# A change to a kernel

A Trainium2 kernel in Tile. Each change is traced through the code before it is run; then its result is given, and at the end why.

## The inputs

From the reference program:

~~~python
D_MODEL = 2048
BATCH = 1
SEQ = 128
DEPTH = 2
DEC_BATCH = 1
DEC_SEQ = 512
PAST_LEN = 256
GRID_W = 64
HEAD_DIM = 128
Q_BLOCK = 128
WINDOW = 128
ROPE_THETA = 10000.0
EPS = 1e-6
NEG_INF = -1e30
N_EVEN = (DEPTH + 1) // 2
N_ODD = DEPTH // 2
MIX_W = D_MODEL
HALF_W = MIX_W // 2
A_HEADS = HALF_W // HEAD_DIM
A_KV = A_HEADS // 4
A_GROUP = A_HEADS // A_KV
A_W = A_HEADS * HEAD_DIM
A_KV_W = A_KV * HEAD_DIM
B_W = HALF_W
C_HEADS = HALF_W // (2 * HEAD_DIM)
C_V_DIM = 2 * HEAD_DIM
C_QK_W = 2 * C_HEADS * HEAD_DIM
C_W = C_HEADS * C_V_DIM
D_HEADS = HALF_W // HEAD_DIM
D_KV = D_HEADS // 4
D_GROUP = D_HEADS // D_KV
D_W = D_HEADS * HEAD_DIM
D_KV_W = D_KV * HEAD_DIM
EVEN_SPLIT = (A_W, A_KV_W, A_KV_W, A_W, B_W, B_W, B_W, B_W)
ODD_SPLIT = (C_QK_W, C_QK_W, C_W, C_W, D_W, D_KV_W, D_KV_W, D_W)
EVEN_IN = sum(EVEN_SPLIT)
ODD_IN = sum(ODD_SPLIT)
kernel_name = 'hybrid_diffusion_prefix_trunk_step'
~~~

The reference program's inputs, by name, type and shape:

~~~text
x_prompt: float32 [1, 128, 2048]
x_sample: float32 [1, 512, 2048]
cache_a_k: float32 [1, 1, 2, 256, 128]
cache_a_v: float32 [1, 1, 2, 256, 128]
cache_c_k: float32 [1, 1, 2, 4, 256, 128]
cache_c_v: float32 [1, 1, 4, 256, 256]
cache_d_k: float32 [1, 1, 2, 256, 128]
cache_d_v: float32 [1, 1, 2, 256, 128]
c: float32 [1, 2048]
c_ctx: float32 [2048]
norm_g: float32 [2, 2048]
ada_w: float32 [2, 2048, 6144]
ada_b: float32 [2, 6144]
ev_w_in: float32 [1, 2048, 6656]
ev_w_out: float32 [1, 2048, 2048]
a_q_norm: float32 [1, 128]
a_k_norm: float32 [1, 128]
a_sink: float32 [1, 8]
b_conv: float32 [1, 3, 1024]
od_w_in: float32 [1, 2048, 6656]
od_w_out: float32 [1, 2048, 2048]
c_q_norm: float32 [1, 128]
c_k_norm: float32 [1, 128]
c_lambda: float32 [1, 4, 128]
c_out_norm: float32 [1, 256]
d_q_norm: float32 [1, 128]
d_k_norm: float32 [1, 128]
~~~

## The kernel

This version passes the check below. Parts that the changes do not touch are left out, as marked.

~~~python
import math
from contextlib import ExitStack
import ml_dtypes
import numpy as np
import concourse.bass as bass
import concourse.tile as tile
from concourse import mybir
from concourse._compat import with_exitstack
F32 = mybir.dt.float32
F32R = mybir.dt.float32r
BF16 = mybir.dt.bfloat16
AF = mybir.ActivationFunctionType
ALU = mybir.AluOpType
AX = mybir.AxisListType
PSUM = bass.MemoryType.PSUM
DRAM = bass.MemoryType.DRAM
P = 128
D = 2048
KT = D // P
NS = 512
NP = 128
NT = NS + NP
HALF = NT // 2
CTX = 256
EPS = 1e-6
DONE = object()
LAM_INIT = 0.8 - 0.6 * math.exp(-0.3 * 1)
SCALE = P ** -0.5
SPLIT = slice(NS, NT)
EV = {n: o for n, o in zip(("q", "k", "v", "g", "u", "b", "c", "h"),
                           (0, 1024, 1280, 1536, 2560, 3584, 4608, 5632))}
OD = {n: o for n, o in zip(("cq", "ck", "cv", "cg", "dq", "dk", "dv", "dg"),
                           (0, 1024, 2048, 3072, 4096, 5120, 5376, 5632))}
P_BUFS = 4
W_BUFS = 4
TRANS = [0, 3, 4, 5]
GRACE = 3
RAW_AHEAD = 5
SPLIT_AHEAD = 3
N_FILL0 = 9
N_FILL1 = 13
FILL0 = 0.85
FILL1 = 1.2
FILL2 = 1.0
@with_exitstack
def trunk_kernel(ctx: ExitStack, tc: tile.TileContext, I: dict, O: dict):
    nc = tc.nc
    V, A, PE, G = nc.vector, nc.scalar, nc.tensor, nc.gpsimd
    const = ctx.enter_context(tc.tile_pool(name="const", bufs=1))
    hpool = ctx.enter_context(tc.tile_pool(name="h", bufs=1))
    wpool = ctx.enter_context(tc.tile_pool(name="w", bufs=W_BUFS))
    small = ctx.enter_context(tc.tile_pool(name="small", bufs=4))
    dram = ctx.enter_context(tc.tile_pool(name="scratch", bufs=1, space=DRAM))
    pproj = ctx.enter_context(tc.tile_pool(name="pproj", bufs=1, space=PSUM))
    pS = ctx.enter_context(tc.tile_pool(name="pS", bufs=1, space=PSUM))
    pT = ctx.enter_context(tc.tile_pool(name="pT", bufs=2, space=PSUM))
    def psT():
        return pT.tile([P, 512], F32, tag="T", name="T")
    def load_rows(dst, name):
        nc.sync.dma_start(dst, I[name][0].partition_broadcast(P))
    pools = {}
    def open_pool(name):
        pools[name] = tc.tile_pool(name=name, bufs=1, reuse_waits="tile")
        pools["cur"] = pools[name].__enter__()
    def close(name):
        pools.pop(name).__exit__(None, None, None)
    ident = const.tile([P, P], F32, name="ident")
    half = const.tile([P, 8], F32, name="half")
    V.memset(half, -0.5)
    sT = const.tile([P, KT, 32], F32, name="sT")
    V.memset(sT, 0.0)
    vec = const.tile([P, 160], F32, name="vec")
    open_pool("start")
    sp = pre = pools["cur"]
    rows_a = wpool.tile([P, P], F32, tag="raw", name="rows_a")
# ... lines 76 to 80 left out
    rows_b = wpool.tile([P, P], F32, tag="raw", name="rows_b")
# ... lines 82 to 86 left out
    ada_t = [pre.tile([P, 4096], F32, name=f"ada{i}") for i in range(2)]
    ada_sb = pre.tile([P, 512], F32, name="ada_sb")
    h_t = [pre.tile([P, NT], F32, name=f"ht{i}") for i in range(2)]
    th = wpool.tile([32, P], F32, tag="raw", name="th")
    A.activation(th, rows_a[0:32, :], AF.Tanh, scale=0.5)
    V.scalar_tensor_tensor(out=rows_a[0:32, :], in0=th, scalar=1.0, in1=rows_a[0:32, :],
                           op0=ALU.add, op1=ALU.mult)
# ... lines 94 to 102 left out
    ones = const.tile([P, 32], F32, name="ones")
    V.memset(ones, 1.0)
    mod = [const.tile([P, 48, 2], F32, name=f"mod{l}") for l in range(2)]
    gsc = [const.tile([P, KT, 2], F32, name=f"gsc{l}") for l in range(2)]
    hgt = [const.tile([P, KT, 2], F32, name=f"hgt{l}") for l in range(2)]
    def ada_done(l, cb, h=0, n=4):
        fs = slice(cb * 4 + 2 * h, cb * 4 + 2 * h + n)
        which, k0 = cb // 4, (cb % 4) * 4 + 2 * h
        ks = slice(k0, k0 + n)
        if which == 1:
            V.scalar_tensor_tensor(out=gsc[l][:, ks, :], in0=mod[l][:, fs, :], scalar=1.0,
                                   in1=norm_g[l][:, ks][:, :, None].to_broadcast([P, n, 2]),
                                   op0=ALU.add, op1=ALU.mult)
        elif which == 2:
            V.tensor_scalar(hgt[l][:, ks, :], mod[l][:, fs, :], 0.5, None, ALU.mult)
    def ada_src(l, cb, kt, n):
        return I["ada_w"][l, kt * P:(kt + n) * P, cb * 512:(cb + 1) * 512].rearrange("(k p) n -> p k n", p=P)
    def add_bias(l, cb, red, h=0, n=4):
        fs = slice(cb * 4 + 2 * h, cb * 4 + 2 * h + n)
        V.tensor_tensor(mod[l][:, fs, :], red, ada_b[l][:, fs][:, :, None].to_broadcast([P, n, 2]), op=ALU.add)
    def ada_on_pe(l, cb, h=0, n=4):
# ... lines 124 to 138 left out
        red = small.tile([P, n, 2], F32, tag="red", name="red", bufs=2)
# ... lines 140 to 143 left out
    def ada_on_dve(blocks, tags=("acc0", "acc1", "adaw", "adaw", "adaw", "ada_sb2")):
        wt = tags[2:5]
        bufs = 3 if wt[0] == wt[1] else 1
        for l, cb in blocks:
            ap = pools["cur"]
            acc = [ap.tile([P, 512], F32, tag=tags[c], name=f"acc{c}", bufs=1) for c in range(2)]
            for kt in range(KT):
                w = ap.tile([P, 512], F32, tag=wt[kt % 3], name="adaw", bufs=bufs)
                nc.sync.dma_start(w, ada_src(l, cb, kt, 1).rearrange("p k n -> p (k n)"))
                for c in range(2):
                    if kt == 0:
                        V.tensor_scalar(acc[c], w, sT[:, kt, c:c + 1], None, ALU.mult)
                    else:
                        V.scalar_tensor_tensor(out=acc[c], in0=w, scalar=sT[:, kt, c:c + 1], in1=acc[c],
                                               op0=ALU.mult, op1=ALU.add)
                yield
            s = psT()
            for g in range(4):
                c, h = g // 2, g % 2
                PE.matmul(s[32 * g:32 * g + 32, 0:256], ones, acc[c][:, h * 256:(h + 1) * 256],
                          start=True, stop=True, tile_position=(0, 32 * g))
            sb = ap.tile([P, 256], F32, tag=tags[5], name="ada_sb2", bufs=1)
            A.copy(sb, s[:, 0:256])
            t = psT()
            for j in range(2):
                PE.transpose(t[:, j * P:(j + 1) * P], sb[:, j * P:(j + 1) * P], ident)
            t = t[:, 0:256].rearrange("p (j c h x) -> p h j c x", j=2, c=2, h=2)
            for h in range(2):
                add_bias(l, cb, t[:, h, :, :, 0], h, 2)
            ada_done(l, cb)
            ready.add((l, cb))
            yield
    ready = set()
    def need(l, n, fill):
        while (l, 8 + n // 4) not in ready:
            next(fill)
    def split(hi, lo, x):
        A.activation(hi, x, AF.Copy)
        V.tensor_sub(lo, x, hi)
    hs = {}
    def new_h(k):
        t = hpool.tile([P, 2, NT], F32R, tag=f"h{k}", name=f"h{k}")
        hs[k] = t[:, 0, :], t[:, 1, :]
        return hs[k]
    def load_raw(w_ap, col, qd, js=(0, 4)):
        raw = wpool.tile([P, js[1] - js[0], P], F32, tag="raw", name="raw")
        nc.sync.dma_start(raw, w_ap[(qd * 4 + js[0]) * P:(qd * 4 + js[1]) * P, col:col + P]
                          .rearrange("(k p) n -> p k n", p=P))
        return raw
    def split_w(raw):
        wh = wpool.tile(raw.shape, F32R, tag="wh", name="wh")
        wl = wpool.tile(raw.shape, F32R, tag="wl", name="wl")
        split(wh, wl, raw)
        return wh, wl
    HV = ((0, slice(0, HALF)), (1, slice(HALF, NT)))
    def proj_q(pp, part, qd, pos, halves=HV, alone=False, js=(0, 4)):
        wh, wl = part
        for half_i, sl in halves:
            ps = pp[half_i][:, 0:HALF]
            for j in range(*js):
                hi, lo = hs[qd * 4 + j]
                i = j - js[0]
                PE.matmul(ps, wh[:, i, :], hi[:, sl], start=(j == js[0] if alone else (pos == 0 and j == 0)), stop=False)
                PE.matmul(ps, wh[:, i, :], lo[:, sl], start=False, stop=False)
                PE.matmul(ps, wl[:, i, :], hi[:, sl], start=False, stop=(j == js[1] - 1 if alone else (pos == 3 and j == 3)))
    def new_pp(i):
        if i == 2:
            t = pS.tile([P, 1024], F32, tag="S", name="Sp")
            return t[:, 0:512], t[:, 512:1024]
        return tuple(pproj.tile([P, 512], F32, tag=f"p{h}{i}", name=f"p{h}") for h in "ab")
    prep, attn = [], []
    def advance(queue, n):
        for g in queue[:n]:
            if next(g, DONE) is DONE:
                queue.remove(g)
    def drain(queue):
        while queue:
            advance(queue, 1)
    credit = [0.0]
    def slot(fill=None, rate=0.0):
        advance(prep, len(prep))
        advance(attn, 1)
        credit[0] += rate
        while credit[0] >= 1.0:
            next(fill, None)
            credit[0] -= 1.0
    def run_tiles(jobs, w_ap, make_h, fill=None, rate=0.0, ahead=None, order=(0, 1, 2, 3), before=None,
                  last=None, by_half=False, trans=[], grace=0, cut=None):
        if trans:
            lp = tc.tile_pool(name="lead", bufs=1, side="right")
            lead_pool = lp.__enter__()
            sums = {n: lead_pool.tile([P, NT], F32, name=f"sum{n}") for n in trans}
            held = [n for n in range(2 + len(trans)) if n not in trans]
            leads = [n for m in range(len(held) + 1) for n in trans[m:m + 1] + held[m:m + 1]]
            leads += trans[len(held) + 1:]
        else:
            leads, held, lp = list(range(min(3, len(jobs)))), [], None
        lead = len(leads)
        pps = {n: (sums[n][:, 0:HALF], sums[n][:, HALF:NT]) if n in trans
               else new_pp(1 + held.index(n) if trans else n) for n in leads}
        units = [(pos, qd, js) for pos, qd in enumerate(order) for js in (cut if cut and pos == 3 else [(0, 4)])]
        for ui, (pos, qd, js) in enumerate(units):
            parts = {n: split_w(load_raw(w_ap, jobs[n][0], qd, js)) for n in leads[:W_BUFS]}
            for hv in [HV[:1], HV[1:]] if by_half and pos == 0 else [HV]:
                for k in range(4 * qd + js[0], 4 * qd + js[1]):
                    make_h(k, hv) if by_half else make_h(k)
                for n in leads:
                    if ahead and n == leads[1] and ui + 1 < len(units):
                        ahead(*units[ui + 1][1:])
                    if n not in parts:
                        parts[n] = split_w(load_raw(w_ap, jobs[n][0], qd, js))
                    if n in trans:
                        pp = new_pp(0)
                        proj_q(pp, parts[n], qd, pos, alone=True, js=js)
                        for i, sl in HV:
                            if ui == 0:
                                A.copy(pps[n][i], pp[i][:, 0:HALF])
                            else:
                                V.tensor_add(pps[n][i], pps[n][i], pp[i][:, 0:HALF])
                    else:
                        proj_q(pps[n], parts[n], qd, pos, hv, js=js)
                    advance(attn, 1)
        quarters = [(col, qd) for col, _ in jobs[lead:] for qd in range(4)]
        raws, parts = {}, {}
        def run_ahead(t):
            for i in range(len(raws), min(t + RAW_AHEAD, len(quarters))):
                raws[i] = load_raw(w_ap, *quarters[i])
                j = len(parts)
                if j < t + SPLIT_AHEAD and j <= i:
                    parts[j] = split_w(raws[j])
            for j in range(len(parts), min(t + SPLIT_AHEAD, len(quarters))):
                parts[j] = split_w(raws[j])
        def begin(fn, pp):
            g = fn(pp)
            if g is not None:
                prep.append(g)
                advance(prep, 1)
        def settle():
            while pending:
                n = pending.pop(0)
                drain(prep)
                if before:
                    before(n)
                begin(jobs[n][1], pps[n])
            drain(prep)
        pending = list(range(lead))
        run_ahead(0)
        t = 0
        if before:
            settle()
        else:
            n = pending.pop(0)
            begin(jobs[n][1], pps[n])
        for i in range(lead, len(jobs)):
            fn = jobs[i][1]
            pp = new_pp((i - lead) % 2)
            split_last = last is not None and i == len(jobs) - 1
            for qd in range(4):
                proj_q(pp, parts[t], qd, qd, HV[:1] if split_last else HV)
                if before and qd == 0:
                    before(i)
                t += 1
                run_ahead(t)
                if pending and not prep:
                    n = pending.pop(0)
                    begin(jobs[n][1], pps[n])
                slot(fill, rate)
            if split_last:
                first = last(pp, 0)
                next(first)
                for qd in range(4):
                    proj_q(pp, parts[t - 4 + qd], qd, qd, HV[1:])
                    next(first, None)
                for _ in last(pp, 1):
                    pass
                return
            drain(prep)
            if i >= lead + grace and pending:
                settle()
            if lp and not pending and not prep:
                lp.__exit__(None, None, None)
                lp = None
            begin(fn, pp)
    def stage(ap, pp):
        s = ap.tile([P, NT], F32, tag="stg", name="stg", bufs=2)
        for i, sl in HV:
            A.copy(s[:, sl], pp[i][:, 0:HALF])
        return s
    def to_rows(src, sample):
        t = psT()
        for i, b in enumerate(range(4) if sample else (4,)):
            PE.transpose(t[:, i * P:(i + 1) * P], src(b), ident)
        return t if sample else t[:, 0:P]
    def cols_of(t):
        return lambda b: t[:, b * P:(b + 1) * P]
    def gate(ap, pp, dst):
        t = ap.tile([P, NT], F32, tag="stg", name="gt_t", bufs=2)
        for i, sl in HV:
            A.activation(t[:, sl], pp[i][:, 0:HALF], AF.Tanh, scale=0.5)
            V.scalar_tensor_tensor(out=dst[:, sl], in0=t[:, sl], scalar=1.0, in1=pp[i][:, 0:HALF],
                                   op0=ALU.add, op1=ALU.mult)
    def k_gen(ap, pp, tag, src, gain, new_out):
        raw = ap.tile([P, 2, P], F32, tag="ctxk", name="ctxk", bufs=1)
        nc.sync.dma_start(raw, src.rearrange("(c p) d -> p c d", p=P))
        x = stage(ap, pp)
        yield
        ss = small.tile([P, 5], F32, tag="ss", name="ss")
        kg = ap.tile([P, 5, P], F32, tag="rp", name="kg", bufs=3)
        junk = ap.tile([P, P], F32, tag="junk", name="junk", bufs=1)
        for sample in (True, False):
            t = to_rows(cols_of(x), sample)
            for i, b in enumerate(range(4) if sample else (4,)):
                A.activation(junk, t[:, i * P:(i + 1) * P], AF.Square, accum_out=ss[:, b:b + 1])
            if sample:
                V.tensor_mul(kg[:, 0:4, :], t.rearrange("p (b f) -> p b f", b=4),
                             gain[:, None, :].to_broadcast([P, 4, P]))
            else:
                V.tensor_mul(kg[:, 4, :], t, gain)
        r = small.tile([P, 5], F32, tag="r", name="r")
        V.tensor_scalar(ss, ss, 1.0 / P, EPS, ALU.mult, ALU.add)
        G.tensor_tensor(r, ss, half[:, 0:5], op=ALU.pow)
        V.tensor_mul(kg, kg, r[:, :, None].to_broadcast([P, 5, P]))
        nc.gpsimd.dma_start(new_out, kg[:, 4, :])
        m1 = ap.tile([P, 4, P], F32, tag="rp", name="m1", bufs=3)
        m2 = ap.tile([P, 4, P], F32, tag="rp", name="m2", bufs=3)
        x = kg[:, 0:4, :].rearrange("p b (a h f) -> p (b a) h f", a=2, h=2)
        y = m1.rearrange("p b (a h f) -> p (b a) h f", a=2, h=2)
        z = m2.rearrange("p b (a h f) -> p (b a) h f", a=2, h=2)
        V.tensor_mul(y, x, cosR[:, :, None, :].to_broadcast([P, 8, 2, 32]))
        V.scalar_tensor_tensor(out=z[:, :, 0, :], in0=x[:, :, 1, :], scalar=-1.0, in1=sinR,
                               op0=ALU.mult, op1=ALU.mult)
        V.tensor_mul(z[:, :, 1, :], x[:, :, 0, :], sinR)
        V.tensor_add(m1, m1, m2)
        yield
        yield
        drain(attn)
        hi, lo = (ap.tile([P, 896], F32R, tag=tag + t, name=tag + t) for t in "hl")
        st[tag] = (hi, lo)
        t = psT()
        for c in range(2):
            PE.transpose(t[:, c * P:(c + 1) * P], raw[:, c, :], ident)
        split(hi[:, 0:CTX], lo[:, 0:CTX], t[:, 0:CTX])
        t = to_rows(lambda b: m1[:, b, :], True)
        split(hi[:, CTX:CTX + NS], lo[:, CTX:CTX + NS], t)
        t = to_rows(lambda b: kg[:, b, :], False)
        split(hi[:, CTX + NS:CTX + NT], lo[:, CTX + NS:CTX + NT], t)
    def q_gen(ap, pp, tag, gain, then=None, wait=True):
        x = ap.tile([P, NT], F32, tag="stg", name="qx", bufs=2)
        sq = ap.tile([P, NT], F32, tag="stg", name="qsq", bufs=2)
# ... lines 393 to 395 left out
        sw = ap.tile([P, NS], F32, tag="rp", name="qsw", bufs=3)
# ... lines 397 to 399 left out
        m = ap.tile([P, NS], F32, tag="rp", name="qm", bufs=3)
# ... lines 401 to 407 left out
        sb = ap.tile([96, 256], F32, tag="qs", name="qs", bufs=1)
# ... lines 409 to 414 left out
        u = small.tile([P, 6], F32, tag="ss", name="u")
# ... lines 416 to 418 left out
        r6 = small.tile([P, 6], F32, tag="r" + tag, name="r" + tag, bufs=1)
        G.tensor_tensor(r6, u, half[:, 0:6], op=ALU.pow)
        r = [r6[:, c:c + 1] for c in (0, 3, 1, 4, 5)]
        hi, lo = (ap.tile([P, NT], F32R, tag=tag + t, name=tag + t) for t in "hl")
# ... lines 423 to 427 left out
    def ctx_v(ap, src, hi, lo, w):
        raw = ap.tile([P, 2, w], F32, tag="ctxv", name="ctxv", bufs=1)
        nc.sync.dma_start(raw, src.rearrange("(c p) d -> p c d", p=P))
        split(hi[:, 0:2, :], lo[:, 0:2, :], raw)
    def v_gen(ap, pp, src, new_out, w=P, j=0, then=None):
        x = stage(ap, pp)
        yield
        if j == 0:
            drain(attn)
            st["v"] = tuple(ap.tile([P, 7, w], F32R, tag=t, name=t) for t in ("vh", "vl"))
            ctx_v(ap, src, *st["v"], w)
        hi, lo = st["v"]
        cols = slice(j * P, (j + 1) * P)
        t = to_rows(cols_of(x), True)
        split(hi[:, 2:6, cols], lo[:, 2:6, cols], t.rearrange("p (b f) -> p b f", b=4))
        t = to_rows(cols_of(x), False)
        vp = ap.tile([P, P], F32, tag="vp", name="vp", bufs=1)
        V.tensor_copy(vp, t)
        split(hi[:, 6, cols], lo[:, 6, cols], vp)
        nc.gpsimd.dma_start(new_out, vp)
        if then:
            attn.append(then())
    def soft(ap, width, s, n, rsc, nsink=None, sink=None):
        nm = small.tile([P, 1], F32, tag="nm", name="nm")
        V.tensor_reduce(nm, s, axis=AX.X, op=ALU.max, negate=True)
        if sink is None:
            V.tensor_scalar(nm, nm, rsc, None, ALU.mult)
        else:
            V.tensor_scalar(nm, nm, rsc, nsink, ALU.mult, ALU.min)
        p = ap.tile([P, width], F32, tag="P", name="p", bufs=P_BUFS)
        l = small.tile([P, 1], F32, tag="l", name="l")
        A.activation(p[:, 0:n], s, AF.Exp, scale=rsc, bias=nm, accum_out=l)
        if sink is not None:
            es = small.tile([P, 1], F32, tag="es", name="es")
            A.activation(es, sink, AF.Exp, bias=nm)
            V.tensor_add(l, l, es)
        rl = small.tile([P, 1], F32, tag="rl", name="rl")
        V.reciprocal(rl, l)
        return p, rl, l
    def pt_group(ap, pieces):
        t = psT()
        n = len(pieces) * P
        for i, p in enumerate(pieces):
            PE.transpose(t[:, i * P:(i + 1) * P], p, ident)
        hi = ap.tile([P, 512], F32R, tag="pth", name="pth", bufs=2)
        lo = ap.tile([P, 512], F32R, tag="ptl", name="ptl", bufs=2)
        split(hi[:, 0:n], lo[:, 0:n], t[:, 0:n])
        return hi, lo
    def scores(q, blk, k, segs, masks=()):
        s = pS.tile([P, 1024], F32, tag="S", name="S")
        bs = slice(blk * P, (blk + 1) * P)
        for dst, k0, n in segs:
            ms = [(m, o) for m, o in masks if dst <= o < dst + n]
            d, ks = s[:, dst:dst + n], slice(k0, k0 + n)
            PE.matmul(d, q[0][:, bs], k[0][:, ks], start=True, stop=False)
            PE.matmul(d, q[0][:, bs], k[1][:, ks], start=False, stop=False)
            PE.matmul(d, q[1][:, bs], k[0][:, ks], start=False, stop=not ms)
            for i, (m, o) in enumerate(ms):
                PE.matmul(s[:, o:o + P], identb, m, start=False, stop=(i == len(ms) - 1))
        return s
    PROMPT_SEGS = [(0, CTX + NS - P, 2 * P)]
    DENSE_SEGS = [(128, 0, 384), (512, 384, 384)]
    def blk_plan(blk, banded):
        if blk == 4:
            return PROMPT_SEGS, (), P, 2 * P, [6]
        if not banded:
            return DENSE_SEGS, (), 128, 896, [0, 1, 2, 3, 4, 5]
        lo_b, hi_b = max(0, blk - 1), min(3, blk + 1)
# ... lines 496 to 503 left out
    def pair_gen(ap, width, k, banded, emit, done, sinks):
        v = st["v"]
        ps, pts, os = {}, {}, {}
        def plan(u):
            return blk_plan(u, banded)
        def groups(u, cs):
            last = len(plan(u)[4])
            for c0 in cs:
                if c0 < last:
                    pts[u, c0] = pt_group(ap, [p[:, c * P:(c + 1) * P] for c in range(c0, min(c0 + 2, last))
                                               for p in ps[u]])
        def weigh(u, cs):
            chunks = plan(u)[4]
            if u not in os:
                os[u] = psT()[:, 0:256]
            for c0 in cs:
                for i in range(c0, min(c0 + 2, len(chunks))):
                    c, js, pt = chunks[i], slice((i - c0) * 256, (i - c0) * 256 + 256), pts[u, c0]
                    PE.matmul(os[u], v[0][:, c, :], pt[0][:, js], start=(i == 0), stop=False)
                    PE.matmul(os[u], v[0][:, c, :], pt[1][:, js], start=False, stop=False)
                    PE.matmul(os[u], v[1][:, c, :], pt[0][:, js], start=False, stop=(i == len(chunks) - 1))
            if max(cs) + 2 >= len(chunks):
                emit(u, os.pop(u))
        def score(u, j):
            segs, masks, lo, hi, _ = plan(u)
            q = st[f"q{j}"]
            s = scores(q, u, k, segs, masks)
            p, rl, _ = soft(ap, width, s[:, lo:hi], hi - lo, q[2][u], *sinks[j])
            V.tensor_scalar(p[:, 0:hi - lo], p[:, 0:hi - lo], rl, None, ALU.mult)
            ps.setdefault(u, []).append(p)
# ... lines 534 to 549 left out
    CS = ((0, slice(0, HALF), slice(0, HALF), 0),
          (1, slice(HALF, NS), slice(0, NS - HALF), 0),
          (1, slice(NS, NT), slice(NS - HALF, HALF), 1))
    TOKS = ((slice(0, NS), 0), (SPLIT, 1))
    band = const.tile([P, 3, P], BF16, name="band")
    mask_lo, mask_hi, identb = (band[:, i, :] for i in range(3))
    tables = const.tile([P, 1536], F32, name="tables")
    cosR, sinR = (tables[:, o:o + 256].rearrange("p (b f) -> p b f", f=32) for o in (0, 256))
    cosT, sinT = tables[:, 512:1024], tables[:, 1024:1536]
    gain_rows = const.tile([P, 3, P], F32, name="gain_rows")
    gains = {n: vec[:, 154 + i:155 + i] for i, n in enumerate(("a_q_norm", "c_q_norm", "d_q_norm"))}
    gains.update({n: gain_rows[:, i, :] for i, n in enumerate(("a_k_norm", "c_k_norm", "d_k_norm"))})
    sink = const.tile([P, 8], F32, name="sink")
    nsink = const.tile([P, 8], F32, name="nsink")
    nlam = const.tile([P, 1], F32, name="nlam")
    ada_rest = [(0, cb) for cb in range(8, 12)] + [(1, cb) for cb in (4, 0, 5, 1, 6, 2, 7, 3, 8, 9, 10, 11)]
    fill0 = ada_on_dve(ada_rest[:N_FILL0], ("acc0", "acc1", "adaw", "adaw", "adaw", "z"))
    fill1 = ada_on_dve(ada_rest[N_FILL0:N_FILL1])
    fill2 = ada_on_dve(ada_rest[N_FILL1:], ("k0h", "k0l", "q0h", "q0l", "q1h", "k1h"))
    ydram = [dram.tile([P, NT], F32, name=f"yd{k}") for k in range(KT)]
    x0dram = [dram.tile([P, 4 * NT + 1], F32, name=f"x0d{g}") for g in range(4)]
    xdram = [dram.tile([P, NT], F32, name=f"xd{k}") for k in range(KT)]
    y = [None] * KT
    st = {}
    def save_y(*ks):
        for k in ks:
            nc.gpsimd.dma_start(ydram[k], y[k])
    def y_maker(tags, width, held=()):
        def make(k):
            if k in held:
                drain(attn)
                t = y[k]
            else:
                t = pools["cur"].tile([P, width], F32, tag=tags[k % len(tags)], name="yin", bufs=4 // len(tags))[:, 0:NT]
                nc.sync.dma_start(t, ydram[k])
            hi, lo = new_h(k)
            split(hi, lo, t)
        return make
    xTm = [sp.tile([P, 4 * NT + 1], F32, name=f"xT{g}") for g in range(4)]
    xT = [t[:, 0:4 * NT].rearrange("p (j t) -> p j t", j=4) for t in xTm]
    rx = sp.tile([P, 5], F32, name="rx")
    rows = tables[:, 0:NT]
    def x_load(b):
        src = I["x_sample"][0, b * P:(b + 1) * P, :] if b < 4 else I["x_prompt"][0]
        ts = []
        for g in range(2):
            ts.append(hpool.tile([P, 1024], F32, tag=f"h{15 - 2 * b - g}", name="xb"))
            nc.sync.dma_start(ts[g], src[:, g * 1024:(g + 1) * 1024])
        return ts
    def x_block(b, ts):
        s4 = small.tile([P, 2], F32, tag="s4", name="s4")
        for g in range(4):
            ta = psT()
            for j in range(4):
                o = g % 2 * 512 + j * P
                PE.transpose(ta[:, j * P:(j + 1) * P], ts[g // 2][:, o:o + P], ident)
            (A.copy if g == 3 else V.tensor_copy)(xT[g][:, :, b * P:(b + 1) * P],
                                                  ta.rearrange("p (j t) -> p j t", j=4))
            if g % 2 == 0:
                junk = pS.tile([P, 1024], F32, tag="S", name="sqj")
                A.activation(junk, ts[g // 2], AF.Square, accum_out=s4[:, g // 2:g // 2 + 1])
        ss = small.tile([P, 1], F32, tag="nm", name="ssx")
        V.tensor_reduce(ss, s4, axis=AX.X, op=ALU.add)
        V.tensor_scalar(ss, ss, 1.0 / D, EPS, ALU.mult, ALU.add)
        G.tensor_tensor(rx[:, b:b + 1], ss, half[:, 0:1], op=ALU.pow)
    def x_rows(bs):
        t = psT()
        for i, b in enumerate(bs):
            PE.matmul(t[:, i * P:(i + 1) * P], rx[:, b:b + 1].to_broadcast([P, P]), ident, start=True, stop=True)
        A.copy(rows[:, bs[0] * P:(bs[-1] + 1) * P], t[:, 0:len(bs) * P])
    def ada_group(g, js):
        for cb in (4 + g, g):
            ada_on_pe(0, cb, js[0] // 2, js[1] - js[0])
        if g == 3 and js[1] == 4:
            for i, n in enumerate(("a_k_norm", "c_k_norm", "d_k_norm")):
                load_rows(gain_rows[:, i, :], n)
            nc.sync.dma_start(band, I["k_band"])
            load_rows(sink, "a_sink")
    xs = [x_load(b) for b in range(5)]
    for b in range(5):
        x_block(b, xs[b])
    ada_on_pe(0, 4)
    x_rows((0, 1, 2, 3))
    x_rows((4,))
    ada_on_pe(0, 0)
    def h0_maker(k):
        x = xT[k // 4][:, k % 4, :]
        t = h_t[k % 2]
        for sl, c in TOKS:
            V.scalar_tensor_tensor(out=t[:, sl], in0=x[:, sl], scalar=gsc[0][:, k, c:c + 1], in1=rows[:, sl],
                                   op0=ALU.mult, op1=ALU.mult)
        hi, lo = new_h(k)
        for sl, c in TOKS:
            A.activation(hi[:, sl], t[:, sl], AF.Identity, bias=mod[0][:, k, c:c + 1])
            V.scalar_tensor_tensor(out=lo[:, sl], in0=t[:, sl], scalar=mod[0][:, k, c:c + 1], in1=hi[:, sl],
                                   op0=ALU.add, op1=ALU.subtract)
        for g in {4: (0,), 8: (1,), 12: (2,), 13: (3,)}.get(k, ()):
            V.tensor_copy(xTm[g][:, 4 * NT:], lo[:, 0:1])
            nc.gpsimd.dma_start(x0dram[g], xTm[g])
        if k == KT - 1:
            nc.sync.dma_start(tables, I["k_tables"])
            close("start")
            V.tensor_scalar(nsink, sink, -1.0, None, ALU.mult)
            open_pool("even")
    def k_job(tag, src, gain, new_out):
        return lambda pp: k_gen(pools["cur"], pp, tag, src, gains[gain], new_out)
    def v_job(src, new_out, *a):
        return lambda pp: v_gen(pools["cur"], pp, src, new_out, *a)
    def q_job(tag, gain, then=None):
        return lambda pp: q_gen(pools["cur"], pp, tag, gains[gain], then)
    def y_pair(i):
        t = pools["cur"].tile([P, 2, NT], F32, tag="y", name="y", bufs=2)
        y[i], y[i + 1] = t[:, 0, :], t[:, 1, :]
        return t
    gated = {}
    def gate_job(i):
        def f(pp):
            if i - i % 2 not in gated:
                gated[i - i % 2] = y_pair(i - i % 2)
            gate(pools["cur"], pp, y[i])
        return f
    def pair_then(width, kk, i, banded, gated):
        def then():
            t = gated[i] if i in gated else y_pair(i)
            def emit(blk, o):
                d, o = t[:, :, blk * P:(blk + 1) * P], o.rearrange("p (j q) -> p j q", j=2)
                if i in gated:
                    V.tensor_mul(d, o, d)
                else:
                    A.copy(d, o)
            def done():
                if i in gated:
                    save_y(i, i + 1)
            sinks = [(nsink[:, j:j + 1], sink[:, j:j + 1]) if banded else () for j in (i, i + 1)]
            return pair_gen(pools["cur"], width, st[kk], banded, emit, done, sinks)
        return then
    def late_gate_job(i, load=False):
        def f(pp):
            ap = pools["cur"]
            if i < 8:
                drain(attn)
            if load and i % 2 == 0:
                y_pair(i)
                for k in (i, i + 1):
                    nc.sync.dma_start(y[k], ydram[k])
            t = ap.tile([P, NT], F32, tag="stg", name="gt_t", bufs=2)
            g = ap.tile([P, NT], F32, tag="rp", name="gg", bufs=3)
            for j, sl in HV:
                A.activation(t[:, sl], pp[j][:, 0:HALF], AF.Tanh, scale=0.5)
                V.scalar_tensor_tensor(out=g[:, sl], in0=t[:, sl], scalar=1.0, in1=pp[j][:, 0:HALF],
                                       op0=ALU.add, op1=ALU.mult)
            V.tensor_mul(y[i], y[i], g)
            if not load:
                save_y(i)
        return f
    def u_job(pp):
        st["u"] = stage(pools["cur"], pp)
    def c_job(i):
        def f(pp):
            ap = pools["cur"]
            z = ap.tile([P, 644], F32, tag="z", name="z", bufs=1)
            for c in (0, 513, 514, 643):
                V.memset(z[:, c:c + 1], 0.0)
            u = st["u"]
            V.tensor_mul(z[:, 1:1 + HALF], pp[0][:, 0:HALF], u[:, 0:HALF])
            V.tensor_mul(z[:, 1 + HALF:1 + NS], pp[1][:, 0:NS - HALF], u[:, HALF:NS])
            V.tensor_mul(z[:, 515:643], pp[1][:, NS - HALF:HALF], u[:, SPLIT])
            t = ap.tile([P, 642], F32, tag="rp", name="cv", bufs=3)
            V.tensor_scalar(t, z[:, 0:642], conv_w[:, 0, i:i + 1], None, ALU.mult)
            for j in (1, 2):
                V.scalar_tensor_tensor(out=t, in0=z[:, j:j + 642], scalar=conv_w[:, j, i:i + 1], in1=t,
                                       op0=ALU.mult, op1=ALU.add)
            st["cv"] = t
        return f
    def b_job(i):
        def f(pp):
            if i % 2 == 0:
                y_pair(8 + i)
            t, d = st["cv"], y[8 + i]
            V.tensor_mul(d[:, 0:HALF], pp[0][:, 0:HALF], t[:, 0:HALF])
            V.tensor_mul(d[:, HALF:NS], pp[1][:, 0:NS - HALF], t[:, HALF:NS])
            V.tensor_mul(d[:, SPLIT], pp[1][:, NS - HALF:HALF], t[:, 514:642])
        return f
    jobs = []
    def b_tiles(i):
        for n, fn in (("u", u_job), ("c", c_job(i)), ("b", b_job(i)), ("h", late_gate_job(8 + i))):
            jobs.append((EV[n] + i * P, fn))
    for i in range(4):
        kv, h = i // 2, 2 * i
        if i % 2 == 0:
            jobs.append((EV["k"] + kv * P, k_job("k0", I["cache_a_k"][0, 0, kv], "a_k_norm", O["new_a_k"][0, 0, kv])))
            jobs.append((EV["v"] + kv * P, v_job(I["cache_a_v"][0, 0, kv], O["new_a_v"][0, 0, kv])))
        jobs.append((EV["q"] + h * P, q_job("q0", "a_q_norm")))
        jobs.append((EV["q"] + (h + 1) * P, q_job("q1", "a_q_norm", pair_then(640, "k0", h, True, gated))))
        b_tiles(i)
        for j in (h, h + 1):
            jobs.append((EV["g"] + j * P, late_gate_job(j) if i else gate_job(j)))
    for i in range(4, 8):
        b_tiles(i)
    u0, c0, b0, h0, g0, g1 = jobs[4:10]
    jobs[0:10] = [u0, jobs[0], jobs[1], g0, jobs[2], jobs[3], g1, c0, b0, h0]
    run_tiles(jobs, I["ev_w_in"][0], h0_maker, fill0, FILL0, ada_group, trans=TRANS, grace=GRACE, cut=((0, 2), (2, 4)))
    drain(prep)
    for _ in fill0:
        pass
    x1 = [None] * KT
    make_y0 = y_maker(("q0h", "q0l", "q1h", "q1l"), NT)
    def y0_maker(k):
        make_y0(k)
        if k == KT - 1:
            close("even")
            open_pool("mid")
            st["acc"] = pools["cur"].tile([P, NT], F32, name="acc")
    def out_load(n):
        st["o", n] = pools["cur"].tile([P, NT], F32, tag="o", name="o", bufs=3)
        nc.sync.dma_start(st["o", n], x0dram[n // 4][:, n % 4 * NT:(n % 4 + 1) * NT])
    def out_before(n):
        if n == 0:
            out_load(0)
        if n + 1 < KT:
            out_load(n + 1)
    def out_sum(n, pp, cs):
        if x1[n] is None:
            x1[n] = pools["cur"].tile([P, NT], F32, name=f"x1_{n}")
        for i, dsl, ssl, c in cs:
            V.scalar_tensor_tensor(out=x1[n][:, dsl], in0=pp[i][:, ssl], scalar=hgt[0][:, n, c:c + 1],
                                   in1=st["o", n][:, dsl], op0=ALU.mult, op1=ALU.add)
    def out_job(n):
        def f(pp):
            mp, acc = pools["cur"], st["acc"]
            need(0, n, fill0)
            out_sum(n, pp, CS)
            nc.gpsimd.dma_start(xdram[n], x1[n])
            if n == 0:
                A.activation(acc, x1[n], AF.Square)
            else:
                sq = mp.tile([P, NT], F32, tag="sq", name="sq", bufs=1)
                A.activation(sq, x1[n], AF.Square)
                V.tensor_add(acc, acc, sq)
        return f
    def out_last(pp, h):
        n, mp, sl = KT - 1, pools["cur"], HV[h][1]
        out_sum(n, pp, CS[:1] if h == 0 else CS[1:])
        if h == 0:
            st["sq"] = mp.tile([P, NT], F32, tag="sq", name="sq", bufs=1)
            st["rbc"] = mp.tile([P, NT], F32, name="rbc")
        A.activation(st["sq"][:, sl], x1[n][:, sl], AF.Square)
        yield
        starts = [HALF * h, HALF * h + P, HALF * (h + 1) - P]
        tot = psT()
        ss = small.tile([P, 3], F32, tag="ss", name="ss1")
        r = small.tile([P, 3], F32, tag="r", name="r1")
        for i, s in enumerate((st["acc"], st["sq"])):
            for b, o in enumerate(starts):
                PE.matmul(tot[:, 4 * i + b:4 * i + b + 1], s[:, o:o + P], ones[:, 0:1], start=True, stop=True)
            if i == 0:
                V.tensor_scalar(ss, tot[:, 0:3], 1.0 / D, EPS, ALU.mult, ALU.add)
            else:
                V.scalar_tensor_tensor(out=ss, in0=tot[:, 4:7], scalar=1.0 / D, in1=ss, op0=ALU.mult, op1=ALU.add)
        G.tensor_tensor(r, ss, half[:, 0:3], op=ALU.pow)
        yield
        rt = psT()
        for b, (o, w) in enumerate(((0, P), (P, P), (2 * P, HALF - 2 * P))):
            PE.matmul(rt[:, o:o + w], r[:, b:b + 1].to_broadcast([P, P]), ident[:, P - w:P], start=True, stop=True)
        A.copy(st["rbc"][:, sl], rt[:, 0:HALF])
        if h == 1:
            nc.gpsimd.dma_start(xdram[n], x1[n])
    run_tiles([(n * P, out_job(n)) for n in range(KT)], I["ev_w_out"][0], y0_maker, fill1, FILL1,
              before=out_before, last=out_last)
    for _ in fill1:
        pass
    def h1_maker(k, hv):
        if len(hv) == 2 or hv[0][0] == 0:
            new_h(k)
            st["ht", k] = pools["cur"].tile([P, NT], F32, tag=f"ht{k % 4}", name="ht", bufs=1)
        t = st["ht", k]
        hi, lo = hs[k]
        toks = TOKS if len(hv) == 2 else (((0, slice(0, HALF), 0, 0),), CS[1:])[hv[0][0]]
        for sl, c in [(x[-3], x[-1]) if len(x) == 4 else x for x in toks]:
            V.scalar_tensor_tensor(out=t[:, sl], in0=x1[k][:, sl], scalar=gsc[1][:, k, c:c + 1],
                                   in1=st["rbc"][:, sl], op0=ALU.mult, op1=ALU.mult)
            A.activation(t[:, sl], t[:, sl], AF.Identity, bias=mod[1][:, k, c:c + 1])
        al = slice(hv[0][1].start, hv[-1][1].stop)
        split(hi[:, al], lo[:, al], t[:, al])
        if k == KT - 1:
            close("mid")
            open_pool("odd")
            odd_start()
    def odd_start():
        ap = pools["cur"]
        lam4 = ap.tile([P, 4, P], F32, tag="rp", name="lam4", bufs=3)
        nc.sync.dma_start(lam4, I["c_lambda"][0].rearrange("a d -> (a d)").partition_broadcast(P)
                          .rearrange("p (a d) -> p a d", a=4))
        lp = ap.tile([P, 2, P], F32, tag="rp", name="lp", bufs=3)
        V.tensor_mul(lp, lam4[:, 0:4:2, :], lam4[:, 1:4:2, :])
        ls = small.tile([P, 2], F32, tag="ls", name="ls", bufs=1)
        V.tensor_reduce(ls, lp, axis=AX.X, op=ALU.add)
        le = small.tile([P, 2], F32, tag="le", name="le", bufs=1)
# ... lines 848 to 850 left out
        con = ap.tile([P, 2 * P], F32, name="con")
# ... lines 852 to 854 left out
    def diff_then(h):
        def then():
            return diff_gen(pools["cur"], h, gated.get(2 * h))
        return then
    def diff_gen(ap, h, gt):
        v = st["v"]
        t = y_pair(2 * h) if gt is None else gt
        ps, pts, ons, rls = {}, {}, {}, {}
        maps = []
        def score(u, m):
            segs, masks, lo, hi, _ = blk_plan(u, False)
            n = hi - lo
            q = st[f"q{m}"]
# ... lines 868 to 873 left out
            w = small.tile([P, 1], F32, tag="w", name="w")
# ... lines 875 to 878 left out
        def groups(u):
            n = len(blk_plan(u, False)[4])
            pts[u] = [pt_group(ap, [ps[u][:, i * P:(i + 1) * P] for i in range(c0, min(c0 + 4, n))])
                      for c0 in range(0, n, 4)]
        def weigh(u):
            chunks = blk_plan(u, False)[4]
            last = len(chunks) - 1
            o = psT()[:, 0:256]
            for i, c in enumerate(chunks):
                ph, pl = (x[:, (i % 4) * P:(i % 4) * P + P] for x in pts[u][i // 4])
                PE.matmul(o, ph, v[0][:, c, :], start=(i == 0), stop=False)
                PE.matmul(o, ph, v[1][:, c, :], start=False, stop=False)
                PE.matmul(o, pl, v[0][:, c, :], start=False, stop=(i == last))
            on = ap.tile([P, 256], F32, tag="on", name="on", bufs=2)
            V.tensor_scalar(on, o, rls[u], None, ALU.mult)
            ssq = small.tile([P, 1], F32, tag="ssq", name="ssq")
            junk = ap.tile([P, 256], F32, tag="junk2", name="junk2")
            A.activation(junk, on, AF.Square, accum_out=ssq)
            V.tensor_scalar(ssq, ssq, 1.0 / 256, EPS, ALU.mult, ALU.add)
            rn = small.tile([P, 1], F32, tag="rn", name="rn")
# ... lines 899 to 901 left out
        def out(u):
            x = psT()
            for j in range(2):
                PE.transpose(x[:, j * P:(j + 1) * P], ons[u][:, j * P:(j + 1) * P], ident)
            d, x = t[:, :, u * P:(u + 1) * P], x[:, 0:256].rearrange("p (j q) -> p j q", j=2)
            if gt is None:
                A.copy(d, x)
            else:
                V.tensor_mul(d, x, d)
# ... lines 911 to 927 left out
    jobs = []
# ... lines 929 to 942 left out
    for n in range(4):
# ... lines 944 to 947 left out
        jobs.append((OD["dq"] + h * P, q_job("q0", "d_q_norm")))
        jobs.append((OD["dq"] + (h + 1) * P, q_job("q1", "d_q_norm", pair_then(768, f"k{kv}", 8 + h, False, gated))))
        for j in range(2):
            jobs.append((OD["dg"] + (h + 2 + j) * P, gate_job(10 + h + j)) if n < 3 else
                        (OD["cg"] + heads[0] * 256 + j * P, late_gate_job(2 * heads[0] + j, True)))
    run_tiles(jobs, I["od_w_in"][0], h1_maker, by_half=True)
    drain(prep)
    advance(attn, 1)
    fp = pools["cur"]
    def fin_load(n):
        st["xr", n] = fp.tile([P, NT], F32, tag="stg", name="xr", bufs=2)
        nc.sync.dma_start(st["xr", n], xdram[n])
    def fin_sum(n, pp, cs):
        xr = st["xr", n]
        for i, dsl, ssl, c in cs:
            V.scalar_tensor_tensor(out=xr[:, dsl], in0=pp[i][:, ssl], scalar=hgt[1][:, n, c:c + 1],
                                   in1=xr[:, dsl], op0=ALU.mult, op1=ALU.add)
    def fin_job(n):
        def f(pp):
            fin_load(n)
            need(1, n, fill2)
            fin_sum(n, pp, CS)
            xr = st["xr", n]
            yield
            ot = fp.tile([P, 5, P], F32, tag="rp", name="ot", bufs=3)
            A.copy(ot[:, 0:4, :], to_rows(cols_of(xr), True).rearrange("p (b f) -> p b f", b=4))
            A.copy(ot[:, 4, :], to_rows(cols_of(xr), False))
            nc.gpsimd.dma_start(O["y_sample"][0, :, n * P:(n + 1) * P].rearrange("(b p) d -> p b d", p=P), ot[:, 0:4, :])
            nc.gpsimd.dma_start(O["y_prompt"][0, :, n * P:(n + 1) * P], ot[:, 4, :])
        return f
    def fin_last(pp, h):
        n = KT - 1
        if h == 0:
            fin_load(n)
            st["ot"] = fp.tile([P, 5, P], F32, tag="rp", name="ot", bufs=3)
# ... lines 983 to 992 left out
        if h == 1:
            V.tensor_copy(ot[:, 4, :], t[:, 2 * P:3 * P])
            nc.scalar.dma_start(O["y_prompt"][0, :, n * P:(n + 1) * P], ot[:, 4, :])
    run_tiles([(n * P, fin_job(n)) for n in range(KT)], I["od_w_out"][0],
              y_maker(("P",), 768, (6, 7, 14, 15)), fill2, FILL2, order=(0, 2, 1, 3), last=fin_last)
    close("odd")
_INS = ["x_prompt", "x_sample", "cache_a_k", "cache_a_v", "cache_c_k", "cache_c_v", "cache_d_k", "cache_d_v",
        "c", "c_ctx", "norm_g", "ada_w", "ada_b", "ev_w_in", "ev_w_out", "a_q_norm", "a_k_norm", "a_sink",
        "b_conv", "od_w_in", "od_w_out", "c_q_norm", "c_k_norm", "c_lambda", "c_out_norm", "d_q_norm", "d_k_norm"]
_OUTS = {"y_prompt": (1, 128, 2048), "y_sample": (1, 512, 2048),
# ... lines 1003 to 1009 left out
    def rows(a):
        return np.ascontiguousarray(a.astype(np.float32).reshape(4, P, 2, 32).transpose(1, 0, 2, 3).reshape(P, 256))
    def cols(a, sign):
        a = a.astype(np.float32)
        return np.ascontiguousarray(np.stack([sign * a, a], axis=2).reshape(NS, P).T)
# ... lines 1015 to 1019 left out
def kernel(**inputs):
    import concourse.bacc as _bacc
    from concourse.bass_utils import run_bass_kernel_spmd as _run
    nc = _bacc.Bacc("TRN2", target_bir_lowering=False, num_devices=1, dynamic_dma_scratch_size=8192)
    arrays, I, O = {}, {}, {}
    data = {n: np.ascontiguousarray(inputs[n]) for n in _INS}
    data.update(_shape_constants())
    for name, a in data.items():
        arrays[f"in_{name}"] = a
        I[name] = nc.dram_tensor(f"in_{name}", a.shape, mybir.dt.from_np(a.dtype), kind="ExternalInput").ap()
    for name, shape in _OUTS.items():
        O[name] = nc.dram_tensor(f"out_{name}", shape, F32, kind="ExternalOutput").ap()
# ... lines 1032 to 1036 left out
~~~

## The check

Each version is built for the chip and then run in the instruction-level simulator with its race detector on. The run must end, and the outputs must be finite and agree with the reference within bounds. A version can fail by a data race, a semaphore race, a deadlock, NaN or inf, wrong values, a read of memory that it has not written, or a refusal by the build. The simulator fills memory that was never written with NaN and refuses most reads of bytes that still belong to an earlier tile. Tile gives a tile its slot at its first write; tiles of one tag take their slots in the order in which the code first writes them, while other ready work may be reordered; a deadlock over slots is found when the kernel is built.

## Change 1, to the kernel above

~~~diff
--- before.py
+++ after.py
@@ -228,7 +228,7 @@
             next(fill, None)
             credit[0] -= 1.0
     def run_tiles(jobs, w_ap, make_h, fill=None, rate=0.0, ahead=None, order=(0, 1, 2, 3), before=None,
-                  last=None, by_half=False, trans=[], grace=0, cut=None):
+                  last=None, by_half=False, trans=[], grace=0, cut=None, summed=None, led=None):
         if trans:
             lp = tc.tile_pool(name="lead", bufs=1, side="right")
             lead_pool = lp.__enter__()
@@ -260,9 +260,13 @@
                                 A.copy(pps[n][i], pp[i][:, 0:HALF])
                             else:
                                 V.tensor_add(pps[n][i], pps[n][i], pp[i][:, 0:HALF])
+                        if summed:
+                            summed(ui, n, pps[n])
                     else:
                         proj_q(pps[n], parts[n], qd, pos, hv, js=js)
                     advance(attn, 1)
+        if led:
+            led()
         quarters = [(col, qd) for col, _ in jobs[lead:] for qd in range(4)]
         raws, parts = {}, {}
         def run_ahead(t):
@@ -643,14 +647,17 @@
             A.activation(hi[:, sl], t[:, sl], AF.Identity, bias=mod[0][:, k, c:c + 1])
             V.scalar_tensor_tensor(out=lo[:, sl], in0=t[:, sl], scalar=mod[0][:, k, c:c + 1], in1=hi[:, sl],
                                    op0=ALU.add, op1=ALU.subtract)
-        for g in {4: (0,), 8: (1,), 12: (2,), 13: (3,)}.get(k, ()):
-            V.tensor_copy(xTm[g][:, 4 * NT:], lo[:, 0:1])
-            nc.gpsimd.dma_start(x0dram[g], xTm[g])
         if k == KT - 1:
             nc.sync.dma_start(tables, I["k_tables"])
-            close("start")
             V.tensor_scalar(nsink, sink, -1.0, None, ALU.mult)
-            open_pool("even")
+    def keep(ui, n, pp):
+        g = {(3, 0): 0, (3, 4): 1, (4, 0): 2, (4, 4): 3}.get((ui, n))
+        if g is not None:
+            V.tensor_copy(xTm[g][:, 4 * NT:], pp[1][:, 0:1])
+            nc.gpsimd.dma_start(x0dram[g], xTm[g])
+    def even_start():
+        close("start")
+        open_pool("even")
     def k_job(tag, src, gain, new_out):
         return lambda pp: k_gen(pools["cur"], pp, tag, src, gains[gain], new_out)
     def v_job(src, new_out, *a):
@@ -748,7 +755,8 @@
         b_tiles(i)
     u0, c0, b0, h0, g0, g1 = jobs[4:10]
     jobs[0:10] = [u0, jobs[0], jobs[1], g0, jobs[2], jobs[3], g1, c0, b0, h0]
-    run_tiles(jobs, I["ev_w_in"][0], h0_maker, fill0, FILL0, ada_group, trans=TRANS, grace=GRACE, cut=((0, 2), (2, 4)))
+    run_tiles(jobs, I["ev_w_in"][0], h0_maker, fill0, FILL0, ada_group, trans=TRANS, grace=GRACE, cut=((0, 2), (2, 4)),
+              summed=keep, led=even_start)
     drain(prep)
     for _ in fill0:
         pass
~~~

### Trace

1. Hunks in order.
 - `run_tiles` gains `summed=None, led=None`.
 - In the lead loop, `summed(ui, n, pps[n])` runs after each accumulation of a `trans` tile. After the loop, `led()` runs.
 - `h0_maker` loses the four saves of `xTm[g]` to `x0dram[g]` at k = 4, 8, 12, 13, and loses `close("start")` and `open_pool("even")` at k = 15. The `tables` load and the `nsink` computation stay.
 - New `keep` does the saves, taking its one-column value from `pp[1][:, 0:1]` instead of `lo[:, 0:1]`. New `even_start` swaps the pools.
 - The first `run_tiles` call passes `summed=keep, led=even_start`. No semaphore is written by hand, no tag or shape is new, and no PSUM tile is added.

2. Do all four saves run? `TRANS = [0, 3, 4, 5]`, so `held = [n for n in range(2 + len(trans)) if n not in trans]` gives [1, 2] out of 0..5. The comprehension for `leads` gives [0, 1] for m = 0, [3, 2] for m = 1, [4] for m = 2, and `trans[3:]` adds 5: `leads` = [0, 1, 3, 2, 4, 5].
 With `cut=((0, 2), (2, 4))` at pos 3, the units are ui 0, 1, 2 with js (0, 4), ui 3 with (0, 2) and ui 4 with (2, 4). The keys of `keep` are (3, 0), (3, 4), (4, 0) and (4, 4). Units 3 and 4 exist, and 0 and 4 are both in `trans`, so `summed` is called for each exactly once. Groups 0, 1, 2, 3 are each saved once. Every other pair, such as (0, 0) or (4, 5), returns None, and the test is `g is not None`, so g = 0 is not lost.

3. Is the saved content the same x? `xTm[g][:, 0:4 * NT]` is written only by the copies in `x_block`; `h0_maker` only reads it, into `t`. The extra column 4*NT = 2560 is written just before each DMA by `V.tensor_copy(xTm[g][:, 4 * NT:], pp[1][:, 0:1])`, so the DMA of all 2561 columns reads no unwritten byte. `out_load` reads columns `n % 4 * NT:(n % 4 + 1) * NT`, at most column 2559, so the value of the extra column never reaches a result.

4. Is the new operand legal and written? For n in `trans`, `pps[n]` is `(sums[n][:, 0:HALF], sums[n][:, HALF:NT])`, an SBUF pair from the lead pool. `pp[1][:, 0:1]` is column 320 of `sums[n]`, [P, 1] F32. The destination is [P, 1] F32 in SBUF, starting at byte 10240, a multiple of 4. At ui 3, `sums[0]` and `sums[4]` hold the A.copy of ui 0 and the adds of ui 1 to 3, all earlier in code order. Both halves are done before the call, as `if summed:` stands after the `for i, sl in HV` loop. The source closes as written, finite and legal.

5. Does the copy race with the next add? At ui 4, `V.tensor_add(pps[0][1], ...)` overwrites the column that `keep` read at ui 3. Both are VectorE instructions on a tile that Tile tracks, so the write-after-read edge is recorded. The copy after an add is a same-engine read-after-write; the Trainium skill's VectorE page warns that the pipeline drain does not make that safe without a semaphore, and Tile places semaphores from its access history. No manual critical section surrounds these lines, so the edge is Tile's to emit.

6. Is `xTm[g]` still read when its copy is written? Group 0 is read for k 0..3 in unit 0, group 1 in unit 1, group 2 in unit 2, group 3 for k 12, 13 in unit 3 and k 14, 15 in unit 4. Saves come in units 3, 3, 4, 4, with group 3's after the makers of k 14 and 15 in the code. The copy also touches a column that no maker reads. Nothing writes the tile after its DMA until the pool closes.

7. Does anything use `pools["cur"]` between the old swap at k = 15 and `led()`? After k = 15 in unit 4, the loop over `leads` does `load_raw`, `split_w`, `new_pp(0)`, `proj_q`, the adds and `advance(attn, 1)`. Raw and split tiles come from `wpool`, PSUM from `pproj` and `pS`. `attn` is empty, since no job has begun. `ahead` needs `ui + 1 < len(units)`, which is 5 < 5 at unit 4: not called. So the longer life of "start" serves no wrong allocation.
 `ada_group` runs ahead in units 0 to 3, all before the close, so the left-out body of `ada_on_pe`, which it calls, still finds the start tiles `ada_t` and `ada_sb` open.

8. Is "even" open before its first tile? `led()` precedes `run_ahead(0)`, which uses only `wpool`, and precedes `begin(jobs[n][1], pps[n])`. The first job, `u_job`, calls `stage(pools["cur"], pp)`, and `pools["cur"]` is by then "even". `fill0` takes `pools["cur"]` inside its generator body, first run from `slot`, later still. Closed.

9. Pool order and space: "lead" is opened with `side="right"` and stays open when "start" closes, in the old version and in the new one, so the left side is closed innermost first. "start" and "lead" already lived together through all makers. No pool opens in the extended span and no new tag is added there, so the peak does not grow. "even" opens with "lead" still open, as before.

10. Could the later saves make a slot cycle? An even tile, for example `stg`, may overlie `xTm[3]`; under `reuse_waits="tile"` its first write waits for the store to `x0dram[3]`. That store waits for the VectorE copy, then the add of (4, 4), then matmuls of lead 4 and the splits of its weights. All are earlier in the code and none needs an even tile. Lead 5's matmuls come after but need only `wpool`, `pproj` and h tiles. The `tc.tile_pool` "lead" is released only after the pending jobs, and the copies read it before. The dependencies run one way, so no loop forms. On the Pool queue the store waits only for that same VectorE copy.

11. Do the lines left behind keep their order? `nc.sync.dma_start(tables, ...)` overwrites `rows`, which is a view of `tables`; `h0_maker(15)` reads `rows` earlier in the same call, so the tracked edge holds. `nsink` reads `sink`, loaded by `ada_group(3, (2, 4))` at ui 3 before maker 15. Both are const tiles, indifferent to the pool swap.

12. Do the DRAM readers still follow? `x0dram` tiles are read by `out_load` in the second `run_tiles`, after the whole first call; they are Tile tiles of the DRAM pool, so the load waits for the store. The SWDGE stores need the completion semaphore, as the Trainium skill's DMA page says that the same engine or queue does not order a DMA that reads what an earlier DMA wrote; Tile supplies it.

13. The other `run_tiles` calls pass neither argument; `led` is None and `summed` sits in the `n in trans` branch, never reached with `trans=[]`. `keep` and `even_start` are defined in the same function before the call that names them.

14. Weighing: no fault was found. The riskiest new access is the read of `sums[n]` in `keep` and the late store from `xTm[g]` before its bytes go to "even". It closes by `led()` standing after the whole lead loop, with every store already traced and released per tile. The forecast is a pass, with the residual doubt in slot scheduling over the delayed release.

Verdict before the run: it passes the check (chance of passing: 91 in 100).

### Result

The version passed the check. It also gave the right result on a Trainium2 chip.

## Why change 1 passed

A near version produced NaN or inf:

~~~text
NonfiniteError: x0d2_146 has 81920 nan elements, 100%
~~~

From that version to this one:

~~~diff
--- before.py
+++ after.py
@@ -652,5 +652,5 @@
             V.tensor_scalar(nsink, sink, -1.0, None, ALU.mult)
     def keep(ui, n, pp):
-        g = {(4, 0): 0, (4, 4): 1, (5, 0): 2, (5, 4): 3}.get((ui, n))
+        g = {(3, 0): 0, (3, 4): 1, (4, 0): 2, (4, 4): 3}.get((ui, n))
         if g is not None:
             V.tensor_copy(xTm[g][:, 4 * NT:], pp[1][:, 0:1])
~~~

The likeliest break was the table in `keep`: each group reaches DRAM only if its (ui, n) key really occurs. With `cut=((0, 2), (2, 4))` only pos 3 is split, so `units` has five entries, ui 0 to 4. `TRANS` contains 0 and 4, and `summed` runs once per unit for each. The printed keys (3, 0), (3, 4), (4, 0), (4, 4) therefore each occur once, and all four `x0dram` tiles are written before `out_load` reads them.

The near version used (5, 0) and (5, 4) for groups 2 and 3. Unit 5 does not exist, so those stores were never issued. The message fits: `x0d2_146` is group 2's tile, and 81920 = 128 × 640 is the [P, NT] slice that `out_load` takes, all NaN. Group 2 is read before group 3, for n = 8. The deciding rule, that never-written memory holds NaN, is the check's, and the message shows it.

`even_start` after the lead loop keeps `xTm` in an open pool until the last save, and no job tile is needed before it. `pp[1][:, 0:1]` is already written and goes to column 2560, which `out_load` does not read.

The trace in hindsight. The forecast was right. Step 2 decided it: it listed the lead order, counted units 3 and 4 as the last two, and matched all four keys; the near version fails exactly that count. One false step. Step 10 says "the store waits only for that same VectorE copy". The store of `xTm[3]` also reads bytes written by `A.copy` in `x_block`, which chooses ScalarE for g == 3; those writes are far earlier, so the conclusion stands. Step 7 rests partly on the left-out body of `ada_on_pe`. The pass settles the doubt about slot scheduling in step 14 for the build, and the chip run gave the right result.

To carry over. When stores move from one loop's index to a callback keyed on other indices, list the index pairs that the loop really produces and match every key, since a key that never occurs silently drops its store and leaves a later load reading unwritten memory.
